# A change to a kernel

A Trainium2 kernel in raw Bass. Each change is traced through the code before it is run; then its result is given, and at the end why.

## The inputs

From the reference program:

~~~python
D_MODEL = 1024
BATCH = 1
SEQ = 256
DEPTH = 2
HEAD_DIM = 64
SCALE = HEAD_DIM ** -0.5
ROPE_THETA = 10000.0
NORM_EPS = 1e-5
BAND = 128
A_HEADS = 8
A_KV_HEADS = 2
A_GROUP = A_HEADS // A_KV_HEADS
CMP_BLOCK = 32
CMP_STRIDE = 16
CMP_HIDDEN = 256
SEL_BLOCK = 64
SEL_TOPK = 16
NSA_WINDOW = 512
NSA_QBLOCK = 64
N_BRANCH = 3
B_HEADS = 8
B_KV_HEADS = 2
B_GROUP = B_HEADS // B_KV_HEADS
B_WINDOW = 128
C_HEADS = 16
C_PATTERNS = ((128, 1), (512, 4), (2048, 16))
A_Q = A_HEADS * HEAD_DIM
A_KV = A_KV_HEADS * HEAD_DIM
A_GATES = A_HEADS * N_BRANCH
B_Q = B_HEADS * HEAD_DIM
B_KV = B_KV_HEADS * HEAD_DIM
EVEN_IN = A_Q + 6 * A_KV + A_GATES + B_Q + 2 * B_KV
EVEN_MIX = A_Q + B_Q
ODD_IN = 3 * C_HEADS * HEAD_DIM
ODD_MIX = C_HEADS * HEAD_DIM
FFN_HIDDEN = -(-8 * D_MODEL // (3 * 256)) * 256
N_EVEN = (DEPTH + 1) // 2
N_ODD = DEPTH // 2
D_HEAD = 64
GRID_W = 64
Q_BLOCK = 128
RMS_EPS = 1e-6
H_A = D_MODEL // (2 * D_HEAD)
WIN_R = 8
WIN_C = 16
H_B = D_MODEL // (2 * D_HEAD)
def setup_inputs(seed=0):
    out = dict(first_inputs(seed))
    for name, value in second_inputs(seed + 1).items():
        if name != "x":
            out[name + "_2"] = value
    return out
def setup_inputs(seed=0):
    import zlib
    import numpy as np
    out = dict(_drawn_inputs(seed))
    spreads = {}
    factors = {'attn_norm': 4.511,
     'final_norm': 2.747,
     'cmp_pe_k': 8.0,
     'cmp_pe_v': 7.512,
     'sinks': 6.771,
     'gq_a_2': 6.423,
     'gk_a_2': 6.609,
     'rpb_a_2': 3.394,
     'gq_b_2': 8.0,
     'gk_b_2': 8.0,
     'g_cq_2': 8.0,
     'g_ckv_2': 5.942,
     'gq_c_2': 8.0,
     'gk_c_2': 8.0,
     'gq_d_2': 13.576,
     'lam_q1_2': 36.768,
     'lam_k1_2': 64.0,
     'lam_q2_2': 2.699,
     'lam_k2_2': 37.957,
     'gk_d_2': 4.001,
     'g_sub_d_2': 8.0}
    for name, (base, spread) in spreads.items():
        noise = np.random.default_rng([zlib.crc32(name.encode()), seed]).standard_normal(out[name].shape)
        drawn = base * np.exp(spread * noise) if base else spread * noise
        out[name] = __import__('jax').numpy.asarray(drawn.astype(out[name].dtype))
    for name, factor in factors.items():
        out[name] = (out[name] * factor).astype(out[name].dtype)
    return out
~~~

## The kernel

This version passes the check below. Parts that the changes do not touch are left out, as marked.

~~~python
import numpy as np
import concourse.bass as bass
from concourse import mybir
from contextlib import ExitStack
F32 = mybir.dt.float32
F32R = mybir.dt.float32r
BF16 = mybir.dt.bfloat16
ALU = mybir.AluOpType
ACT = mybir.ActivationFunctionType
AX = mybir.AxisListType
P = 128
T = 256
NT = T // P
D = 1024
KT = D // P
HD = 64
SCALE = HD ** -0.5
FFN = 2816
FT = FFN // P
NEG = -1.0e30
EPS_1, EPS_2 = 1e-5, 1e-6
MLA_D = 96
LAM_INIT = 0.8 - 0.6 * float(np.exp(-0.3))
CMP = T // 16 - 1
UNIT = 1024
RING = 8
AHEAD = 4
def cut(lo, hi):
    return [(a, min(512, hi - a)) for a in range(lo, hi, 512)]
COLS = {
# ... lines 31 to 41 left out
    def chunk(name, c, tiles, width):
        per = max(k for k in (1, 2, 4, 8) if k * width <= UNIT and tiles % k == 0)
        for k in range(0, tiles, per):
            out.append((name, c, k, per, width))
    def projection(name, which=None):
# ... lines 47 to 71 left out
UNITS = stream()
FIRST, LAST = {}, {}
# ... lines 74 to 76 left out
DENSE, _d = {}, 0
# ... lines 78 to 80 left out
    DENSE[_name] = _d
    _d += _n
FILL, _f = {}, 0
# ... lines 84 to 86 left out
    FILL[_name] = _f
    _f += _n
NORM_HI = {"norm0": 0, "norm1": 4, "norm2": 8, "norm3": 12, "norm5": 16, "norm6": 20}
STAGES = ("attn0", "attn1", "attn2", "attn3")
# ... lines 91 to 96 stand in the diff
    TAB[_name] = (_c, _n)
# ... lines 98 to 106 left out
def net(nc, a, out):
    ctx = ExitStack()
    sems = {}
    def sem(name):
        if name not in sems:
            sems[name] = ctx.enter_context(nc.semaphore(name))
        return sems[name]
    BASE = 16896
    cursor = [BASE]
    def place(name, shape, dtype=F32, at=None):
        size = 2 if dtype == BF16 else 4
        for n in shape[1:]:
            size *= n
        where = cursor[0] if at is None else at
        t = nc.alloc_sbuf_tensor_at(name, shape, dtype, offset=where)
        if at is None:
            cursor[0] = where + (size + 31) // 32 * 32
        return t
    x = place("x", [P, NT, D])
    hT_hi = place("hT_hi", [P, KT, T], F32R)
    hT_lo = place("hT_lo", [P, KT, T], F32R)
# ... lines 128 to 134 left out
    gb = place("gb", [P, D])
# ... lines 136 to 138 left out
    small = place("small", [P, 736])
    w2 = place("w2", [P, 2, 192])
    pe_sb = place("pe_sb", [P, 2, 16])
    gsub = place("gsub", [P, 1])
# ... lines 143 to 148 left out
    hA = place("hA", [P, NT, D])
    tmp = place("tmp", [P, 1536])
    extra = place("extra", [P, 3584])
    reg = place("reg", [P, 24, T])
    prob_at = cursor[0]
# ... lines 154 to 156 left out
    hid_hi = place("hid_hi", [P, FT, T], F32R, at=phase_at)
# ... lines 158 to 165 stand in the diff
    TB, OB, SUM = 4, 6, 3
    tab = lambda n: table[:, TAB[n][0]:TAB[n][0] + TAB[n][1]]
    ident = tab("ident")
# ... lines 169 to 173 left out
    gain = lambda n: gains[:, GAIN[n][0]:GAIN[n][0] + GAIN[n][1]]
# ... lines 175 to 177 left out
    gT = z[:, 4608:6656].rearrange("p (k t) -> p k t", k=KT)
# ... lines 179 to 184 left out
    lo_q = extra[:, 0:1536].rearrange("p (t n) -> p t n", t=NT)
# ... lines 186 to 199 stand in the diff
    esink = small[:, 280:296].rearrange("p (h t) -> p h t", t=NT)
    lam = small[:, 296:300]
    cm, cden, cfac = small[:, 300:316], small[:, 316:332], small[:, 332:348]
    cexp = small[:, 352:592]
# ... lines 204 to 210 stand in the diff
    acc_free = [sem("acc_free_0"), sem("acc_free_1")]
    t_filled = sem("t_filled")
    t_drained = [sem("t_drained_even"), sem("t_drained_odd")]
    t_hi = sem("t_hi")
    scores_ready, max_ready, exp_ready = sem("scores_ready"), sem("max_ready"), sem("exp_ready")
    probs_ready, pv_done = sem("probs_ready"), sem("pv_done")
    mix_prod, mix_hi, mix_lo = sem("mix_prod"), sem("mix_hi"), sem("mix_lo")
    even_up, silu_ready, hid_ready = sem("even_up"), sem("silu_ready"), sem("hid_ready")
    hid32_ready, hid_hi_ready = sem("hid32_ready"), sem("hid_hi_ready")
    def unit_parts(n):
        name, c, k0, ks, w = UNITS[n]
# ... lines 222 to 237 left out
    def halves(n):
        _, _, _, ks, w = UNITS[n]
        return tuple(t[:, n % RING, 0:ks * w].rearrange("p (k n) -> p k n", k=ks) for t in (w_hi, w_lo))
# ... lines 241 to 257 left out
        w, buf, lo = {"qp": (P, z0, 0), "qr": (P, hA, 0), "bq": (P, z0, 1304), "q": (P, z1, 0), "k": (P, z1, 1024),
                      "qa": (P, z2, 0), "ka": (P, z2, 512), "qb": (P, z2, 1536), "qd": (P, z3, 416),
                      "kd": (P, z3, 928), "qc": (MLA_D, lo_q, 0), "kc": (MLA_D, hA, 0)}[kind]
        return buf[:, t, lo + i * w:lo + (i + 1) * w]
    def pair_row(stage, kind, h):
        lo = HD * (h % 2)
        return reg[lo:lo + HD, BLOCK[stage][kind, h // 2], :]
    def dup_row(stage, kind, h, like):
        lo = HD * (like % 2)
# ... lines 267 to 336 left out
    def norm_dst(stage):
        def f(buf, k):
            t, k4 = k // 2, 4 * (k % 2)
            return buf[:, k4:k4 + 4, t * P:(t + 1) * P]
        return f
# ... lines 342 to 356 stand in the diff
        chain = [0]
        def link(ins):
            chain[0] += 1
            ins.then_inc(sem("pool_chain"), 1)
            pool.wait_ge(sem("pool_chain"), chain[0])
# ... lines 362 to 369 stand in the diff
        for t in range(NT):
            pool.wait_ge(acc_free[t], DENSE["w_in_e"] + 2)
            src = z0[:, t, 512:768].rearrange("p (h d) -> p h d", d=HD)
# ... lines 373 to 383 stand in the diff
            for u in range(6):
                dr = u - 2 - half
                src = bass.AP(rp.tensor, rp.offset + (dr + 7) * 31 + 15 - 63, [[1, 64], [15 * 31, 8], [1, 64]])
                pool.dma_start(bias_na[64 * half:64 * half + 64, :, u, :], src).then_inc(sem("bias_in"), 16)
                n_bias += 16
        pool.wait_ge(sem("bias_in"), n_bias)
        for half in range(2):
# ... lines 391 to 398 left out
        pool.sem_inc(sem("bias_ready"), 1)
        power("qa", hrs[:, 0:16], hss[:, 0:16], 16)
# ... lines 401 to 415 stand in the diff
        split_to = [0]
        def split(upto):
            for u in range(split_to[0], min(upto, len(UNITS))):
                act.wait_ge(slot_full[u % RING], LANDED[u])
                if u >= RING:
                    act.wait_ge(units_used, u - RING + 1)
                size = UNITS[u][3] * UNITS[u][4]
                n.activation(w_hi[:, u % RING, 0:size], w_raw[:, u % RING, 0:size], ACT.Copy).then_inc(hi_ready, 1)
            split_to[0] = max(split_to[0], min(upto, len(UNITS)))
        def load_gain(k, wait, dst=None):
# ... lines 426 to 437 stand in the diff
                act.wait_ge(t_filled, f + 1)
                n.activation(norm_dst(stage)(hT_hi, k), ps[:, TB + f % 2, :].rearrange("p (b t) -> p b t", b=4),
                             ACT.Copy).then_inc(t_hi, 1)
# ... lines 441 to 448 left out
        def take(name, c, dst, dense=None, done=None):
# ... lines 450 to 453 left out
        def chunk(name, c, buf):
            done = LAST[name, c]
            split(done + AHEAD)
            take(name, c, (buf, *COLS[name][0][c]), done=done)
# ... lines 458 to 482 left out
        def attention(stage):
            inst, i0, f0 = INST[stage], INST0[stage], FILL[stage]
            base = next_units(stage)
            for s in range(len(inst) + LAG + 4):
# ... lines 487 to 501 left out
                if 0 <= j < len(inst) and (f0 + j) % 2 == 0:
# ... lines 503 to 507 left out
                    n.activation(probT[:, i % 2, 0:w], ps[:, TB, 0:w], ACT.Copy).then_inc(t_drained[0], 1)
                e = s - LAG - 3
                if e >= 0 and e < len(inst) and inst[e]["ends"]:
# ... lines 511 to 516 stand in the diff
                act.wait_ge(pv_done, INST0[stage] + e + 1)
# ... lines 518 to 532 left out
               .then_inc(sem("small_in"), 16)
# ... lines 534 to 540 stand in the diff
        n.activation(ident_r[:, :], ident, ACT.Copy)
        n.activation(mask_b[:, :, :], masks[:, 0:2, :], ACT.Copy)
        n.activation(logc[:, 0, :], masks[:, 2, :], ACT.Copy).then_inc(sem("narrow"), 1)
# ... lines 544 to 555 left out
        chunk("w_in_e", 4, z0)
# ... lines 557 to 574 stand in the diff
        attention("attn0")
        def projection_out(name):
# ... lines 577 to 587 stand in the diff
            chunk("w_qkv_o", c, z1)
            if 1 <= c < 5:
# ... lines 590 to 602 stand in the diff
            act.wait_ge(sem(name + "_in"), 1)
            n.activation(tmp_heads(src), src, ACT.Square).then_inc(sem(name + "_sq"), 1)
# ... lines 605 to 615 left out
        gate_chunks("w_in_e_2", (5, 6), DENSE["gate_e"])
# ... lines 617 to 623 stand in the diff
        squares("qd", heads(z3[:, :, 416:928]), 8)
        for k in range(2):
            f = FILL["lora"] + k
            act.wait_ge(t_filled, f + 1)
# ... lines 628 to 633 left out
        for c, (lo, w) in enumerate(cut(0, 768)):
# ... lines 635 to 638 left out
        for c, (lo, w) in enumerate(cut(0, 1024)):
# ... lines 640 to 647 left out
            act.wait_ge(sem(name + "_in"), 1)
# ... lines 649 to 654 left out
    def _(dve):
# ... lines 656 to 658 left out
        def link(ins):
            chain[0] += 1
            ins.then_inc(sem("dve_chain"), 1)
            dve.wait_ge(sem("dve_chain"), chain[0])
        def signal(ins, name, k=1):
            ins.then_inc(sem(name), 1)
            dve.wait_ge(sem(name), k)
        def split(upto):
            for u in range(split_to[0], min(upto, len(UNITS))):
                dve.wait_ge(hi_ready, u + 1)
                size = UNITS[u][3] * UNITS[u][4]
# ... lines 670 to 695 stand in the diff
                if f % 2:
                    dve.wait_ge(t_filled, f + 1)
# ... lines 698 to 703 left out
        def take(d, buf, lo, w, done):
            dve.wait_ge(units_used, done)
            v.tensor_copy(buf[:, 1, lo:lo + w], ps[:, 2 * (d % 2) + 1, 0:w]).then_inc(acc_free[1], 1)
        def chunk(name, c, buf):
            done = LAST[name, c]
# ... lines 709 to 725 stand in the diff
            sh = [P, NT, H, half]
# ... lines 727 to 747 left out
        def attention(stage, at_step=None):
# ... lines 749 to 805 left out
        def mix_low(stage, e):
# ... lines 807 to 818 left out
# ... lines 819 to 831 stand in the diff
        chunk("w_in_e", 1, z0)
        rotate(heads(z0[:, :, 768:896]), [kd[:, :, 4:6, 0, :], kd[:, :, 4:6, 1, :]], rope, 2, 32)
        dve.sem_inc(sem("ks_ready"), 1)
# ... lines 835 to 837 left out
        dve.sem_inc(sem("kw_ready"), 1)
        drain("prep0", range(4, 7))
# ... lines 840 to 846 stand in the diff
                    pr = slice(64 * l2, 64 * l2 + 64)
# ... lines 848 to 862 left out
        link(v.tensor_scalar(small[:, 200:248], small[:, 200:248], 1.0, None, ALU.add))
# ... lines 864 to 869 stand in the diff
# ... lines 870 to 883 left out
        link(v.tensor_reduce(out=cm, in_=ce, axis=AX.X, op=ALU.max))
# ... lines 885 to 887 left out
        link(v.tensor_reduce(out=cden, in_=ce, axis=AX.X, op=ALU.add))
# ... lines 889 to 897 left out
        f = FILL["cmp_p"]
# ... lines 899 to 915 stand in the diff
                sec = heads(z1[:, :, 512 * c:512 * c + 512])
                rotate(sec, [sec], rope_q if c < 2 else rope, 8, 32)
                dve.sem_inc(sem("qk1_ready"), 1)
# ... lines 919 to 933 stand in the diff
            sq = tmp_heads(src)
# ... lines 935 to 938 left out
        def head_scale(name, at, H, w, src, g=None):
            dve.wait_ge(sem(name + "_rstd"), 1)
# ... lines 941 to 997 left out
        dve.sem_inc(sem("kb_ready"), 1)
# ... lines 999 to 1007 stand in the diff
                link(v.tensor_tensor_reduce(out=tmp[:, 0:w], in0=z3[:, t, lo:lo + w], in1=z3[:, t, lo:lo + w],
                                            scale=1.0 / w, scalar=0.0, op0=ALU.mult, op1=ALU.add,
                                            accum_out=hss[:, 2 * t + k:2 * t + k + 1]))
        signal(v.tensor_scalar(hss[:, 0:4], hss[:, 0:4], EPS_2, None, ALU.add), "lora_ms")
        for k in range(2):
            link(v.tensor_tensor_reduce(out=tmp[:, 0:HD], in0=gain(f"lam_q{k + 1}_2"), in1=gain(f"lam_k{k + 1}_2"),
                                        scale=1.0, scalar=0.0, op0=ALU.mult, op1=ALU.add,
# ... lines 1015 to 1026 left out
        for k in range(2):
            f = FILL["lora"] + k
            dve.wait_ge(sem("lora_hi"), k + 1)
            v.tensor_tensor(lr_lo[:, 2 * k:2 * k + 2, :].rearrange("p b t -> p (b t)"), ps[:, TB + f % 2, :],
                            lr_hi[:, 2 * k:2 * k + 2, :].rearrange("p b t -> p (b t)").bitcast(F32), ALU.subtract)\
             .then_inc(t_drained[f % 2], 1)
# ... lines 1033 to 1038 stand in the diff
        chunk("w_in_o_2", 2, z3)
        head_stats("kd", 20, 8, HD, kd_)
        split(LAST["w_cq_b_2", 0] + AHEAD)
        for c, (lo, w) in enumerate(cut(0, 768)):
# ... lines 1043 to 1047 left out
        for c, (lo, w) in enumerate(cut(0, 1024)):
# ... lines 1049 to 1059 left out
        for name, src, at in (("qc", qh, 0), ("kc", kcat, 16)):
            dve.sem_inc(sem(name + "_in"), 1)
# ... lines 1062 to 1067 left out
        for src, ro, gn in ((qh, 0, "gq_c_2"), (kcat, 16, "gk_c_2")):
# ... lines 1069 to 1074 left out
            dve.sem_inc(sem("mla_ready"), 1)
        split(LAST["w_in_o_2", 5] + AHEAD)
# ... lines 1077 to 1106 stand in the diff
        def open_fill(f):
            if f >= 2:
                pe.wait_ge(t_drained[f % 2], f // 2)
        def drained(f):
            pe.wait_ge(t_drained[0], (f + 2) // 2)
            pe.wait_ge(t_drained[1], (f + 1) // 2)
        def transpose_blocks(stage, fills):
            for k in fills:
                f = FILL[stage] + k
                open_fill(f)
                for b, (kind, i) in enumerate(PREP[stage][2 * k:2 * k + 2]):
                    for t in range(NT):
                        src = source(kind, i, t)
                        ins = m.transpose(ps[0:src.shape[1], TB + f % 2, b * T + t * P:b * T + t * P + P], src, ident)
# ... lines 1121 to 1135 stand in the diff
            return m.matmul(o, lhs[0], rhs[1], start=False, stop=stop)
        def chunk(name, c, dense, lhs=(hT_hi, hT_lo), tiles=KT):
# ... lines 1138 to 1143 stand in the diff
                        pe.wait_ge(acc_free[t], dense - 1)
                    for k in range(ks):
                        kk = k0 + k
                        l = tuple(b[:, kk, t * P:(t + 1) * P] for b in lhs)
                        ins = product(ps[:, 2 * (dense % 2) + t, 0:w], l, (wh[:, k, :], wl[:, k, :]),
                                      kk == 0, kk == tiles - 1)
                ins.then_inc(units_used, 1)
# ... lines 1151 to 1179 left out
        def ffn(layer):
            for c in range(FT // 2):
                first, last = FIRST[f"gu{layer}", c], LAST[f"gu{layer}", c]
                pe.wait_ge(lo_ready, last)
                for j in (2 * c, 2 * c + 1):
# ... lines 1185 to 1187 left out
                    for gate in range(2):
                        for u in range(first, last):
                            wh, wl = halves(u)
# ... lines 1191 to 1196 stand in the diff
                            if gate and j % 2:
                                ins.then_inc(units_used, 1)
# ... lines 1199 to 1217 stand in the diff
                if s < len(inst):
# ... lines 1219 to 1264 left out
                if at_step:
                    at_step(s)
        pe.wait_ge(sem("table_in"), 16)
        from_norm(0, "norm0")
        pe.sem_inc(sem("norm0_used"), 1)
        d = DENSE["w_in_e"]
        chunk("w_in_e", 0, d)
        chunk("w_in_e", 1, d + 1)
        pe.wait_ge(sem("q0_ready"), 1)
# ... lines 1274 to 1283 left out
        for t in range(NT):
            pe.wait_ge(acc_free[t], d + 5)
        for s, name in enumerate(("cmp_k_w1", "cmp_v_w1")):
# ... lines 1287 to 1301 stand in the diff
            ins = m.matmul(ps[:, KC, 0:2 * CMP], w2[:, f, 0:128], h1k[:, f, :], start=f == 0, stop=f == 1)
        ins.then_inc(sem("kc"), 1)
        pe.wait_ge(sem("h1v"), 1)
# ... lines 1305 to 1328 left out
        drained(f)
        pe.wait_ge(sem("vc_sb"), 1)
        pe.wait_ge(sem("narrow"), 1)
# ... lines 1332 to 1339 stand in the diff
        from_norm(2, "norm2")
# ... lines 1341 to 1404 left out
        for t in range(NT):
            pe.wait_ge(acc_free[t], DENSE["gate_o"] + 4)
# ... lines 1407 to 1415 stand in the diff
        project_out("w_out_o_2", 28)
    ctx.close()
def rotation(angles, signs, scale=1.0):
# ... lines 1419 to 1432 left out
    count = (i - j <= 128).astype(int) + ((i - j) % 4 == 0) + ((i - j) % 16 == 0)
# ... lines 1434 to 1463 left out
~~~

## The check

Each version is built for the chip and then run in the instruction-level simulator with its race detector on. The run must end, and the outputs must be finite and agree with the reference within bounds. A version can fail by a data race, a semaphore race, a deadlock, NaN or inf, wrong values, a read of memory that it has not written, or a refusal by the build. The simulator fills memory that was never written with NaN and refuses most reads of bytes that still belong to an earlier tile.

## Change 1, to the kernel above

~~~diff
--- before.py
+++ after.py
@@ -91,6 +91,7 @@
 INST0 = {"attn0": 0, "attn1": 24, "attn2": 40, "attn3": 56}
 PAIR0 = {"attn0": 0, "attn1": 8, "attn2": 16, "attn3": 24}
 LAG = 2
+TAIL = 4
 TAB, _c = {}, 0
 for _name, _n in [("ident", 128), ("masks", 1152), ("cmask", 32), ("rope", 256), ("rope_q", 256), ("rope_ax", 256),
                   ("rope_mla", 128), ("rope_part", 64)]:
@@ -158,8 +159,8 @@
     hid_lo = place("hid_lo", [P, FT, T], F32R, at=phase_at + 4 * FT * T)
     silu_g = place("silu_g", [P, 2, T], at=phase_at + 8 * FT * T)
     hid32 = place("hid32", [P, 2, T], at=phase_at + 8 * FT * T + 2048)
-    bt_hi = place("bt_hi", [P, 2, 16, 2 * CMP], F32R, at=prob_at)
-    bt_lo = place("bt_lo", [P, 2, 16, 2 * CMP], F32R, at=prob_at + 3840)
+    bt_hi = place("bt_hi", [P, 2, 16, 32], F32R, at=prob_at)
+    bt_lo = place("bt_lo", [P, 2, 16, 32], F32R, at=prob_at + 4096)
     lr_hi = place("lr_hi", [P, 4, T], F32R, at=prob_at)
     lr_lo = place("lr_lo", [P, 4, T], F32R, at=prob_at + 4096)
     ps = ctx.enter_context(nc.psum_tensor("ps", [P, 8, 512], F32))
@@ -186,14 +187,17 @@
     lo_kv = extra[:, 1536:3584].rearrange("p (t n) -> p t n", t=NT)
     kcat = hA[:, :, 0:768].rearrange("p t (h d) -> p t h d", d=MLA_D)
     h1v = hA[:, 0, 512:1024].rearrange("p (f u h c) -> p f u h c", f=2, u=2, h=4)
+    h1 = tmp[0:32, 1024:1536]
     vbd = hA[:, 1, 512:1024].rearrange("p (u n) -> p u n", u=2)
     od = z[:, 0:1024].rearrange("p (h t) -> p h t", h=4)
     ones = extra[:, 0:P]
     gain_final = prob[:, 0:2, :].rearrange("p b n -> p (b n)")
     tm = lambda h, w=HD: tmp[:, 0:NT * h * w].rearrange("p (t h d) -> p t h d", t=NT, h=h)
+    odp = z[:, 0:1024].rearrange("p (f n) -> p f n", f=2)
+    od_sq = tmp[:, 512:1536].rearrange("p (f n) -> p f n", f=2)
     tmp_heads = lambda ap: tm(ap.shape[2], ap.shape[3])
     bc = lambda ap, shape: ap.to_broadcast(shape)
-    ss, ms, rstd = small[:, 0:2], small[:, 2:4], small[:, 4:6]
+    ss, ms, rstd = small[:, 0:4], small[:, 4:6], small[:, 6:8]
     halfs = small[:, 8:72]
     hss, hrs = small[:, 72:136], small[:, 136:200]
     gates = small[:, 200:248].rearrange("p (t h b) -> p t h b", t=NT, h=8)
@@ -204,7 +208,7 @@
     nsink, ldot = small[:, 592:600], small[:, 600:602]
     h1k = small[:, 604:664].rearrange("p (f n) -> p f n", f=2)
     kcT = small[:, 664:694]
-    H1, KC, VC, CS = ((2, 3), (0, 1)), 6, 7, 0
+    H1, HT, KC, VC, CS = 2, 1, 6, 7, 0
     slot_full = [sem(f"slot_full_{s}") for s in range(RING)]
     hi_ready, lo_ready = sem("hi_ready"), sem("lo_ready")
     units_used = sem("units_used")
@@ -342,15 +346,19 @@
     block = ctx.enter_context(nc.Block())
     @block.sync
     def _(sp):
-        sp.dma_start(x[:, :, :], a["x"][0].rearrange("(t p) n -> p t n", p=P)).then_inc(sem("x_in"), 16)
+        for t in range(NT):
+            sp.dma_start(x[:, t, :], a["x"][0, t * P:(t + 1) * P, :]).then_inc(sem(f"x{t}_in"), 16)
         for n in range(len(UNITS)):
             if n >= RING:
                 sp.wait_ge(units_used, n - RING + 1)
             for dst, src in unit_parts(n):
                 sp.dma_start(dst, src).then_inc(slot_full[n % RING], 16)
-        sp.wait_ge(sem("x_final"), 1)
-        sp.dma_start(out[0].rearrange("(t p) n -> p t n", p=P), x[:, :, :]).then_inc(sem("stored"), 16)
-        sp.wait_ge(sem("stored"), 16)
+        for c in range(2):
+            for t in range(NT):
+                sp.wait_ge(acc_free[t], DENSE["w_out_o_2"] + c + 1)
+                cols = slice(c * 512, c * 512 + 512)
+                sp.dma_start(out[0, t * P:(t + 1) * P, cols], x[:, t, cols]).then_inc(sem("stored"), 16)
+        sp.wait_ge(sem("stored"), 64)
     @block.gpsimd
     def _(pool):
         g = nc.gpsimd
@@ -362,8 +370,13 @@
         def power(name, o, i, n):
             pool.wait_ge(sem(name + "_ms"), 1)
             g.tensor_tensor(o, i, halfs[:, 0:n], ALU.pow).then_inc(sem(name + "_rstd"), 1)
+        def norm_power(k):
+            for t in range(NT):
+                pool.wait_ge(sem(f"norm{k}_ms"), t + 1)
+                g.tensor_tensor(rstd[:, t:t + 1], ms[:, t:t + 1], halfs[:, 0:1], ALU.pow)\
+                 .then_inc(sem(f"norm{k}_rstd"), 1)
         link(g.memset(halfs, -0.5))
-        power("norm0", rstd, ms, 2)
+        norm_power(0)
         g.memset(extra[:, 2560:3072], 0.0).then_inc(sem("zeros"), 1)
         pool.wait_ge(sem("norm0_used"), 1)
         g.memset(hA[:, :, 512:1024], 0.0).then_inc(sem("zeros"), 1)
@@ -373,11 +386,14 @@
             for c in range(2):
                 ins = g.tensor_copy(kd[:, t, 0:4, c, :], src)
         ins.then_inc(sem("cmp_dup"), 1)
-        power("norm1", rstd, ms, 2)
-        power("norm2", rstd, ms, 2)
-        power("norm3", rstd, ms, 2)
-        power("norm4", rstd, ms, 2)
-        power("norm5", rstd, ms, 2)
+        norm_power(1)
+        norm_power(2)
+        norm_power(3)
+        for t in range(NT):
+            for k in (4, 5):
+                pool.wait_ge(sem(f"norm{k}_ms"), t + 1)
+                g.tensor_tensor(rstd[:, t:t + 1], ms[:, t:t + 1], halfs[:, 0:1], ALU.pow)\
+                 .then_inc(sem(f"norm{k}_rstd"), 1)
         rp = a["rpb_a_2"]
         n_bias = 0
         for half in range(2):
@@ -401,15 +417,22 @@
         power("ka", hrs[:, 16:32], hss[:, 16:32], 16)
         power("qb", hrs[:, 32:48], hss[:, 32:48], 16)
         power("kb", hrs[:, 48:52], hss[:, 48:52], 4)
-        power("norm6", rstd, ms, 2)
+        norm_power(6)
         power("lora", hrs[:, 0:4], hss[:, 0:4], 4)
         power("qd", hrs[:, 4:20], hss[:, 4:20], 16)
         power("kd", hrs[:, 20:36], hss[:, 20:36], 16)
         power("mla", hrs[:, 0:32], hss[:, 0:32], 32)
+        pool.wait_ge(sem("gsub_ready"), 1)
+        for t in range(NT):
+            pool.wait_ge(acc_free[t], DENSE["gate_o"] + 4)
+        gd = gT[:, 4:8, :].rearrange("p (f h) t -> p f (h t)", f=2)
+        link(g.tensor_scalar(gd, gd, gsub[:, 0:1], None, ALU.mult))
+        link(g.memset(ones, 1.0))
         for hf in range(2):
-            pool.wait_ge(sem("od_ms"), hf + 1)
-            g.tensor_tensor(tmp[:, 1024:1536], tmp[:, 1024:1536], bc(halfs[:, 0:1], [P, 512]), ALU.pow)\
-             .then_inc(sem("od_rstd"), 1)
+            pool.wait_ge(mix_hi, PAIR0["attn3"] + 2 * hf + 2)
+            link(g.tensor_tensor(od_sq[:, hf, :], odp[:, hf, :], odp[:, hf, :], ALU.mult))
+            pool.sem_inc(sem("od_sq"), 1)
+        g.tensor_tensor(odp, odp, gd, ALU.mult).then_inc(sem("od_gated"), 1)
     @block.scalar
     def _(act):
         n = nc.scalar
@@ -426,12 +449,22 @@
             name, r = NORM_G[k]
             src = a[name][r:r + 1, :] if name != "final_norm" else a[name].rearrange("(o n) -> o n", o=1)
             if wait is not None:
-                act.wait_ge(sem(f"norm{wait}_h"), 2)
+                act.wait_ge(sem(f"norm{wait}_h"), 4)
             act.dma_start(gb[:, :] if dst is None else dst, src.partition_broadcast(P))\
                .then_inc(sem(f"gain{k}_in"), 16)
-        def square_sum(k):
-            act.wait_ge(sem(f"norm{k}_x"), 1)
-            n.activation(hA[:, 0, :], x[:, 0, :], ACT.Square, accum_out=ss[:, 0:1]).then_inc(sem(f"norm{k}_ss"), 1)
+        def square(k, t, c, ready, count):
+            act.wait_ge(ready, count)
+            cols = slice(c * 512, c * 512 + 512)
+            n.activation(hA[:, t, cols], x[:, t, cols], ACT.Square, scale=D ** -0.5,
+                         accum_out=ss[:, 2 * t + c:2 * t + c + 1]).then_inc(sem(f"norm{k}_ss"), 1)
+        def squares_out(name, k):
+            for c in range(2):
+                for t in range(NT):
+                    square(k, t, c, acc_free[t], DENSE[name] + c + 1)
+        def squares_down(layer, k):
+            for t in range(NT):
+                for c in range(2):
+                    square(k, t, c, acc_free[t], DENSE[f"down{layer}"] + c + 1)
         def norm_high(stage):
             for k in range(4):
                 f = FILL[stage] + k
@@ -511,6 +544,14 @@
                     mix_high(stage, e)
                 if s >= 3 and s % 2:
                     split(base + min(RING, (s - 1) // 2))
+                if stage == "attn3" and s == 16:
+                    act.wait_ge(sem("od_ms"), 2)
+                    n.activation(tmp[:, 512:1536], tmp[:, 512:1536], ACT.Sqrt).then_inc(sem("od_rms"), 1)
+                if stage == "attn3" and s in (18, 19):
+                    hf = s - 18
+                    act.wait_ge(sem("od_normed"), hf + 1)
+                    n.activation(hT_hi[:, 4 + 2 * hf:6 + 2 * hf, :].rearrange("p h t -> p (h t)"), odp[:, hf, :],
+                                 ACT.Copy).then_inc(sem("od_hi"), 1)
         def mix_high(stage, e):
             p = inst_pair(stage, e)
             if stage in ("attn0", "attn1"):
@@ -534,7 +575,9 @@
         act.dma_start(pe_sb[:, 0, :], a["cmp_pe_k"]).then_inc(sem("small_in"), 16)
         act.dma_start(pe_sb[:, 1, :], a["cmp_pe_v"]).then_inc(sem("small_in"), 16)
         act.dma_start(gsub[:, :], a["g_sub_d_2"].rearrange("o n -> n o")).then_inc(sem("small_in"), 16)
-        square_sum(0)
+        for t in range(NT):
+            for c in range(2):
+                square(0, t, c, sem(f"x{t}_in"), 16)
         split(4)
         act.wait_ge(sem("table_in"), 16)
         n.activation(ident_b[:, :], ident, ACT.Copy)
@@ -557,18 +600,11 @@
         done = LAST["cmp_k_w1", 0]
         split(done + AHEAD)
         act.wait_ge(units_used, done)
-        for f in range(2):
-            ins = n.activation(h1k[:, f, :], ps[:, H1[0][f], 0:2 * CMP], ACT.Silu)
-        ins.then_inc(sem("h1k"), 1)
+        n.activation(h1[:, 0:256], ps[0:32, H1, 0:256], ACT.Silu).then_inc(sem("h1"), 1)
         done = LAST["cmp_v_w1", 0]
         split(done + AHEAD)
         act.wait_ge(units_used, done)
-        act.wait_ge(sem("zeros"), 2)
-        for f in range(2):
-            for u in range(2):
-                ins = n.activation(h1v[:, f, u, :, 0:CMP],
-                                   bc(ps[:, H1[1][f], CMP * u:CMP * u + CMP].unsqueeze(1), [P, 4, CMP]), ACT.Silu)
-        ins.then_inc(sem("h1v"), 1)
+        n.activation(h1[:, 256:512], ps[0:32, H1 + 1, 0:256], ACT.Silu).then_inc(sem("h1"), 1)
         drain("prep0", range(8, 11))
         act.wait_ge(sem("cmp_shift"), 1)
         n.activation(cexp, cexp, ACT.Exp).then_inc(sem("cmp_exp"), 1)
@@ -577,11 +613,11 @@
             for c in range(2):
                 split(LAST[name, c] + AHEAD)
         projection_out("w_out_e")
-        square_sum(1)
+        squares_out("w_out_e", 1)
         norm_high("norm1")
         load_gain(2, 1)
         ffn(0)
-        square_sum(2)
+        squares_down(0, 2)
         norm_high("norm2")
         load_gain(3, 2)
         for c in range(6):
@@ -590,13 +626,16 @@
                 drain("prep1", range(2 * c - 2, 2 * c))
         attention("attn1")
         projection_out("w_out_o")
-        square_sum(3)
+        squares_out("w_out_o", 3)
         norm_high("norm3")
         load_gain(5, 3)
         load_gain(4, 3, dst=gain_final)
         ffn(1)
-        square_sum(4)
-        square_sum(5)
+        for t in range(NT):
+            for c in range(2):
+                square(4, t, c, acc_free[t], DENSE["down1"] + c + 1)
+            for c in range(2):
+                square(5, t, c, sem("norm4_h"), 2 * t + c + 1)
         norm_high("norm5")
         load_gain(6, 5)
         def squares(name, src, count):
@@ -617,7 +656,7 @@
         drain("prep2", range(4, 7))
         attention("attn2")
         projection_out("w_out_e_2")
-        square_sum(6)
+        squares_out("w_out_e_2", 6)
         norm_high("norm6")
         chunk("w_in_o_2", 0, z3)
         chunk("w_in_o_2", 1, z3)
@@ -670,26 +709,38 @@
                 v.tensor_tensor(w_lo[:, u % RING, 0:size], w_raw[:, u % RING, 0:size],
                                 w_hi[:, u % RING, 0:size].bitcast(F32), ALU.subtract).then_inc(lo_ready, 1)
             split_to[0] = max(split_to[0], min(upto, len(UNITS)))
-        def norm(k, eps, transposed=True, g=None):
-            link(v.tensor_tensor_reduce(out=hA[:, 1, :], in0=x[:, 1, :], in1=x[:, 1, :], scale=1.0, scalar=0.0,
-                                        op0=ALU.mult, op1=ALU.add, accum_out=ss[:, 1:2]))
-            dve.wait_ge(sem(f"norm{k}_ss"), 1)
-            signal(v.tensor_scalar(ms, ss, 1.0 / D, eps, ALU.mult, ALU.add), f"norm{k}_ms")
-            dve.wait_ge(sem(f"norm{k}_rstd"), 1)
-            dve.wait_ge(sem(f"gain{k}_in"), 16)
-            for t in range(NT):
-                dst = hA[:, t, :] if transposed else x[:, t, :]
-                v.scalar_tensor_tensor(out=dst, in0=x[:, t, :], scalar=rstd[:, t:t + 1],
-                                       in1=gb[:, :] if g is None else g, op0=ALU.mult, op1=ALU.mult)\
-                 .then_inc(sem(f"norm{k}_h"), 1)
-            dve.wait_ge(sem(f"norm{k}_h"), 2)
-        def norm_low(stage):
-            for k in range(4):
-                f = FILL[stage] + k
-                dve.wait_ge(t_hi, NORM_HI[stage] + k + 1)
-                dst = norm_dst(stage)
-                v.tensor_tensor(dst(hT_lo, k), ps[:, TB + f % 2, :].rearrange("p (b t) -> p b t", b=4),
-                                dst(hT_hi, k).bitcast(F32), ALU.subtract).then_inc(t_drained[f % 2], 1)
+        def stats(k, t, eps, pieces):
+            dve.wait_ge(sem(f"norm{k}_ss"), pieces)
+            v.scalar_tensor_tensor(out=ms[:, t:t + 1], in0=ss[:, 2 * t:2 * t + 1], scalar=eps,
+                                   in1=ss[:, 2 * t + 1:2 * t + 2], op0=ALU.add, op1=ALU.add)\
+             .then_inc(sem(f"norm{k}_ms"), 1)
+        def scale(k, t, q, dst=None, g=None):
+            dve.wait_ge(sem(f"norm{k}_rstd"), t + 1)
+            if t == 0 and q == 0:
+                dve.wait_ge(sem(f"gain{k}_in"), 16)
+            cols = slice(q * 512, q * 512 + 512)
+            v.scalar_tensor_tensor(out=(hA if dst is None else dst)[:, t, cols], in0=x[:, t, cols],
+                                   scalar=rstd[:, t:t + 1], in1=(gb if g is None else g)[:, cols],
+                                   op0=ALU.mult, op1=ALU.mult).then_inc(sem(f"norm{k}_h"), 1)
+        def low(stage, k):
+            f = FILL[stage] + k
+            dve.wait_ge(t_hi, NORM_HI[stage] + k + 1)
+            dst = norm_dst(stage)
+            v.tensor_tensor(dst(hT_lo, k), ps[:, TB + f % 2, :].rearrange("p (b t) -> p b t", b=4),
+                            dst(hT_hi, k).bitcast(F32), ALU.subtract).then_inc(t_drained[f % 2], 1)
+        def norm_first(k, eps, pieces):
+            stats(k, 0, eps, pieces)
+            scale(k, 0, 0)
+            scale(k, 0, 1)
+        def norm_second(k, eps):
+            stage = f"norm{k}"
+            stats(k, 1, eps, 4)
+            low(stage, 0)
+            scale(k, 1, 0)
+            low(stage, 1)
+            scale(k, 1, 1)
+            low(stage, 2)
+            low(stage, 3)
         def drain(stage, fills):
             for k in fills:
                 f = FILL[stage] + k
@@ -709,17 +760,22 @@
             split(done + AHEAD)
             take(DENSE[name] + c, buf, *COLS[name][0][c], done)
             wait_taken(name, c + 1)
-        def add_residual(name, k, done):
-            for t in range(NT):
-                for c in range(2):
-                    d = DENSE[name] + c
-                    if t == 0:
-                        dve.wait_ge(units_used, done[c])
-                    v.tensor_tensor(x[:, t, c * 512:c * 512 + 512], x[:, t, c * 512:c * 512 + 512],
-                                    ps[:, 2 * (d % 2) + t, :], ALU.add).then_inc(acc_free[t], 1)
-                dve.wait_ge(acc_free[t], DENSE[name] + 2)
-                if t == 0 and k is not None:
-                    dve.sem_inc(sem(f"norm{k}_x"), 1)
+        def add(name, t, c):
+            d = DENSE[name] + c
+            cols = slice(c * 512, c * 512 + 512)
+            v.tensor_tensor(x[:, t, cols], x[:, t, cols], ps[:, 2 * (d % 2) + t, :], ALU.add)\
+             .then_inc(acc_free[t], 1)
+        def added(name, t):
+            dve.wait_ge(acc_free[t], DENSE[name] + 2)
+        def add_down(layer, t):
+            name = f"down{layer}"
+            if t == 0:
+                dve.wait_ge(sem("down_first"), layer + 1)
+            else:
+                dve.wait_ge(units_used, LAST[name, FT - 1])
+            add(name, t, 0)
+            add(name, t, 1)
+            added(name, t)
         def rotate(src, dst_list, rt_, H, half):
             t_ = tm(H, 2 * half)
             cos, sin = rt_[:, :, 0, :], rt_[:, :, 1, :]
@@ -819,13 +875,11 @@
             dve.wait_ge(mix_hi, p + 1)
             k = mix_tile(stage, p)
             v.tensor_tensor(hT_lo[:, k, :], src, hT_hi[:, k, :].bitcast(F32), ALU.subtract).then_inc(mix_lo, 1)
-        dve.wait_ge(sem("x_in"), 16)
-        dve.sem_inc(sem("norm0_x"), 1)
-        norm(0, EPS_1)
+        norm_first(0, EPS_1, 2)
+        norm_second(0, EPS_1)
         split(4)
         dve.wait_ge(sem("narrow"), 1)
         link(v.tensor_tensor(logc[:, 1, :], masks[:, 2, :], logc[:, 0, :].bitcast(F32), ALU.subtract))
-        norm_low("norm0")
         chunk("w_in_e", 0, z0)
         rotate(heads(z0[:, :, 0:512]), [heads(hA[:, :, 0:512])], rope_q, 8, 32)
         dve.sem_inc(sem("q0_ready"), 1)
@@ -840,7 +894,8 @@
         dve.wait_ge(t_drained[0], (FILL["prep0"] + 6 + 1) // 2)
         dve.wait_ge(t_drained[1], (FILL["prep0"] + 6) // 2)
         dve.wait_ge(sem("small_in"), 96)
-        bt32 = tmp[:, 0:960].rearrange("p (s l n) -> p s l n", s=2, l=16)
+        bt32 = tmp[:, 0:1024].rearrange("p (s l n) -> p s l n", s=2, l=16)
+        link(v.memset(tmp[:, 0:1024], 0.0))
         for s in range(2):
             for u in range(2):
                 for l2 in range(2):
@@ -864,6 +919,16 @@
         link(v.reciprocal(small[:, 200:248], small[:, 200:248]))
         split(LAST["cmp_v_w1", 0])
         drain("prep0", range(8, 11))
+        dve.wait_ge(sem("h1_T"), 1)
+        dve.wait_ge(sem("zeros"), 2)
+        for f in range(2):
+            ins = v.tensor_copy(h1k[:, f, :], ps[:, HT, 32 * f:32 * f + 2 * CMP])
+        ins.then_inc(sem("h1k"), 1)
+        for f in range(2):
+            for u in range(2):
+                lo = 64 + 32 * f + CMP * u
+                ins = v.tensor_copy(h1v[:, f, u, :, 0:CMP], bc(ps[:, HT, lo:lo + CMP].unsqueeze(1), [P, 4, CMP]))
+        ins.then_inc(sem("h1v"), 1)
         dve.wait_ge(sem("kc"), 1)
         v.tensor_scalar(kcT, ps[:, KC, 0:2 * CMP], SCALE, None, ALU.mult).then_inc(sem("kc_sb"), 1)
         dve.wait_ge(sem("vc"), 1)
@@ -899,17 +964,27 @@
         dve.wait_ge(t_filled, f + 1)
         v.tensor_copy(pcT.rearrange("p u q -> p (u q)"), ps[:, TB + f % 2, :]).then_inc(t_drained[f % 2], 1)
         attention("attn0")
-        def projection_out(name, k):
-            split(LAST[name, 0] + AHEAD)
+        def projection_out(name, index, k, eps):
             split(LAST[name, 1] + AHEAD)
-            add_residual(name, k, [LAST[name, c] for c in range(2)])
-        projection_out("w_out_e", 1)
-        norm(1, EPS_1)
-        norm_low("norm1")
+            dve.wait_ge(units_used, LAST[name, 0])
+            for t in range(NT):
+                add(name, t, 0)
+            dve.wait_ge(sem("out_first"), index)
+            add(name, 0, 1)
+            if k is not None:
+                added(name, 0)
+                norm_first(k, eps, 3)
+            dve.wait_ge(units_used, LAST[name, 1])
+            add(name, 1, 1)
+            if k is not None:
+                added(name, 1)
+                norm_second(k, eps)
+        projection_out("w_out_e", 1, 1, EPS_1)
         ffn(0)
-        add_residual("down0", 2, [LAST["down0", FT - 1]] * 2)
-        norm(2, EPS_1)
-        norm_low("norm2")
+        add_down(0, 0)
+        norm_first(2, EPS_1, 2)
+        add_down(0, 1)
+        norm_second(2, EPS_1)
         for c in range(6):
             chunk("w_qkv_o", c, z1)
             if c < 4:
@@ -919,15 +994,18 @@
             if 1 <= c < 5:
                 drain("prep1", range(2 * c - 2, 2 * c))
         attention("attn1")
-        projection_out("w_out_o", 3)
-        norm(3, EPS_1)
-        norm_low("norm3")
+        projection_out("w_out_o", 2, 3, EPS_1)
         ffn(1)
-        add_residual("down1", 4, [LAST["down1", FT - 1]] * 2)
-        norm(4, EPS_1, transposed=False, g=gain_final)
-        dve.sem_inc(sem("norm5_x"), 1)
-        norm(5, EPS_2)
-        norm_low("norm5")
+        for t in range(NT):
+            add_down(1, t)
+            stats(4, t, EPS_1, 2 * t + 2)
+            scale(4, t, 0, dst=x, g=gain_final)
+            scale(4, t, 1, dst=x, g=gain_final)
+            if t == 0:
+                dve.wait_ge(sem("norm4_h"), 2)
+                norm_first(5, EPS_2, 2)
+        dve.wait_ge(sem("norm4_h"), 4)
+        norm_second(5, EPS_2)
         def head_stats(name, at, H, w, src):
             dve.sem_inc(sem(name + "_in"), 1)
             dve.wait_ge(sem(name + "_sq"), 1)
@@ -999,9 +1077,7 @@
         split(LAST["w_in_e_2", 6] + AHEAD)
         drain("prep2", range(4, 7))
         attention("attn2")
-        projection_out("w_out_e_2", 6)
-        norm(6, EPS_2)
-        norm_low("norm6")
+        projection_out("w_out_e_2", 3, 6, EPS_2)
         chunk("w_in_o_2", 0, z3)
         for t in range(NT):
             for k, (lo, w) in enumerate(((0, 256), (256, 128))):
@@ -1033,6 +1109,7 @@
         link(v.tensor_scalar(gain("gq_c_2"), gain("gq_c_2"), float(MLA_D) ** -0.5, None, ALU.mult))
         link(v.tensor_scalar(gain("gq_d_2"), gain("gq_d_2"), SCALE, None, ALU.mult))
         link(v.tensor_scalar(gsub[:, :], gsub[:, :], 1.0 - LAM_INIT, None, ALU.mult))
+        dve.sem_inc(sem("gsub_ready"), 1)
         head_scale("qd", 4, 8, HD, qd_, gain("gq_d_2"))
         rotate(qd_[:, :, :, 0:16], [qd_[:, :, :, 0:16]], rope_part, 8, 8)
         dve.sem_inc(sem("qd_ready"), 1)
@@ -1077,30 +1154,22 @@
         drain("prep3", range(4, 12))
         def sub_norm(s):
             for hf in range(2):
-                if s == 14 + 2 * hf:
+                if s == 12 + 3 * hf:
+                    dve.wait_ge(sem("od_sum"), hf + 1)
+                    v.tensor_scalar(od_sq[:, hf, :], ps[:, SUM, :], 1.0 / P, EPS_2, ALU.mult, ALU.add)\
+                     .then_inc(sem("od_ms"), 1)
+                if s == 17 + hf:
+                    dve.wait_ge(sem("od_rms"), 1)
+                    link(v.reciprocal(od_sq[:, hf, :], od_sq[:, hf, :]))
                     if hf == 0:
-                        dve.wait_ge(mix_hi, PAIR0["attn3"] + 4)
-                        link(v.memset(ones, 1.0))
-                    o_ = od[:, 2 * hf:2 * hf + 2, :]
-                    sq = tmp[:, 512:1024].rearrange("p (h t) -> p h t", h=2)
-                    signal(v.tensor_tensor(sq, o_, o_, ALU.mult), "od_sq", hf + 1)
-                if s == 15 + 2 * hf:
-                    dve.wait_ge(sem("od_sum"), hf + 1)
-                    var = tmp[:, 1024:1536]
-                    signal(v.tensor_scalar(var, ps[:, SUM, :], 1.0 / P, EPS_2, ALU.mult, ALU.add), "od_ms", hf + 1)
-                    dve.wait_ge(sem("od_rstd"), hf + 1)
-                    o_ = od[:, 2 * hf:2 * hf + 2, :].rearrange("p h t -> p (h t)")
-                    g_ = gT[:, 4 + 2 * hf:6 + 2 * hf, :].rearrange("p h t -> p (h t)")
-                    link(v.tensor_tensor(var, var, o_, ALU.mult))
-                    link(v.scalar_tensor_tensor(out=o_, in0=var, scalar=gsub[:, 0:1], in1=g_, op0=ALU.mult,
-                                                op1=ALU.mult))
-                    hi_ = hT_hi[:, 4 + 2 * hf:6 + 2 * hf, :].rearrange("p h t -> p (h t)")
-                    lo_ = hT_lo[:, 4 + 2 * hf:6 + 2 * hf, :].rearrange("p h t -> p (h t)")
-                    link(v.tensor_copy(hi_, o_))
-                    signal(v.tensor_tensor(lo_, o_, hi_.bitcast(F32), ALU.subtract), "od_done", hf + 1)
+                        dve.wait_ge(sem("od_gated"), 1)
+                    signal(v.tensor_tensor(odp[:, hf, :], odp[:, hf, :], od_sq[:, hf, :], ALU.mult), "od_normed", hf + 1)
+                if s == 19 + hf:
+                    dve.wait_ge(sem("od_hi"), hf + 1)
+                    hi_, lo_ = (b[:, 4 + 2 * hf:6 + 2 * hf, :].rearrange("p h t -> p (h t)") for b in (hT_hi, hT_lo))
+                    v.tensor_tensor(lo_, odp[:, hf, :], hi_.bitcast(F32), ALU.subtract).then_inc(sem("od_done"), 1)
         attention("attn3", sub_norm)
-        projection_out("w_out_o_2", None)
-        dve.sem_inc(sem("x_final"), 1)
+        projection_out("w_out_o_2", 4, None, None)
     @block.tensor
     def _(pe):
         m = nc.tensor
@@ -1121,15 +1190,21 @@
                 ins.then_inc(t_filled, 1)
         def from_norm(k, stage):
             for t in range(NT):
-                pe.wait_ge(sem(f"norm{k}_h"), t + 1)
                 for q in range(2):
+                    pe.wait_ge(sem(f"norm{k}_h"), 2 * t + q + 1)
                     f = FILL[stage] + 2 * t + q
                     open_fill(f)
                     for b in range(4):
                         kt = 4 * q + b
                         ins = m.transpose(ps[:, TB + f % 2, b * P:b * P + P], hA[:, t, kt * P:(kt + 1) * P], ident)
                     ins.then_inc(t_filled, 1)
-            drained(FILL[stage] + 3)
+            drained(FILL[stage] + 2)
+            late[0] = FILL[stage] + 3
+        late = [None]
+        def tile_ready(kk):
+            if kk >= 4 and late[0] is not None:
+                drained(late[0])
+                late[0] = None
         def product(o, lhs, rhs, start, stop):
             m.matmul(o, lhs[1], rhs[0], start=start, stop=False)
             m.matmul(o, lhs[0], rhs[0], start=False, stop=False)
@@ -1138,6 +1213,7 @@
             for u in range(FIRST[name, c], LAST[name, c]):
                 pe.wait_ge(lo_ready, u + 1)
                 _, _, k0, ks, w = UNITS[u]
+                tile_ready(k0 + ks - 1)
                 wh, wl = halves(u)
                 for t in range(NT):
                     if k0 == 0 and dense >= 2:
@@ -1191,6 +1267,7 @@
                             lo = 256 * gate + P * (j % 2)
                             for k in range(2):
                                 kk = UNITS[u][2] + k
+                                tile_ready(kk)
                                 ins = product(ps[:, g % 4, T * gate:T * gate + T],
                                               (wh[:, k, lo:lo + P], wl[:, k, lo:lo + P]),
                                               (hT_hi[:, kk, :], hT_lo[:, kk, :]), kk == 0, kk == KT - 1)
@@ -1199,19 +1276,26 @@
                     if j % 2 == 0:
                         ins.then_inc(even_up, 1)
             d = DENSE[f"down{layer}"]
-            for j in range(FT):
+            def down(j, t):
                 u = FIRST[f"down{layer}", j]
                 pe.wait_ge(lo_ready, u + 1)
-                if j == 0:
-                    pe.wait_ge(hid_ready, (layer + 1) * FT)
                 wh, wl = halves(u)
                 for half in range(2):
-                    for t in range(NT):
-                        cols = slice(half * 512, half * 512 + 512)
-                        l = tuple(b[:, j, t * P:(t + 1) * P] for b in (hid_hi, hid_lo))
-                        ins = product(ps[:, 2 * ((d + half) % 2) + t, :], l, (wh[:, 0, cols], wl[:, 0, cols]),
-                                      j == 0, j == FT - 1)
+                    cols = slice(half * 512, half * 512 + 512)
+                    l = tuple(b[:, j, t * P:(t + 1) * P] for b in (hid_hi, hid_lo))
+                    ins = product(ps[:, 2 * ((d + half) % 2) + t, :], l, (wh[:, 0, cols], wl[:, 0, cols]),
+                                  j == 0, j == FT - 1)
+                return ins
+            pe.wait_ge(hid_ready, (layer + 1) * FT)
+            for j in range(FT - TAIL):
+                for t in range(NT):
+                    ins = down(j, t)
                 ins.then_inc(units_used, 1)
+            for j in range(FT - TAIL, FT):
+                ins = down(j, 0)
+            ins.then_inc(sem("down_first"), 1)
+            for j in range(FT - TAIL, FT):
+                down(j, 1).then_inc(units_used, 1)
         def attention(stage, at_step=None):
             inst, i0, f0 = INST[stage], INST0[stage], FILL[stage]
             for s in range(len(inst) + LAG + 1):
@@ -1287,15 +1371,19 @@
             for u in range(FIRST[name, 0], LAST[name, 0]):
                 pe.wait_ge(lo_ready, u + 1)
                 wh, wl = halves(u)
-                for f in range(2):
-                    for k in range(4):
-                        l = UNITS[u][2] + k
-                        cols = slice(f * P, f * P + P)
-                        ins = product(ps[:, H1[s][f], 0:2 * CMP], (wh[:, k, cols], wl[:, k, cols]),
-                                      (bt_hi[:, s, l, :], bt_lo[:, s, l, :]), l == 0, l == 15)
+                for k in range(4):
+                    l = UNITS[u][2] + k
+                    ins = product(ps[0:32, H1 + s, 0:256], (bt_hi[:, s, l, :], bt_lo[:, s, l, :]),
+                                  (wh[:, k, :], wl[:, k, :]), l == 0, l == 15)
                 ins.then_inc(units_used, 1)
         pe.wait_ge(sem("b_ready"), 1)
         transpose_blocks("prep0", range(8, 11))
+        pe.wait_ge(sem("h1"), 2)
+        for s in range(2):
+            for f in range(2):
+                lo = 32 * (2 * s + f)
+                ins = m.transpose(ps[:, HT, lo:lo + 32], h1[:, 256 * s + P * f:256 * s + P * f + P], ident[0:32, 0:32])
+        ins.then_inc(sem("h1_T"), 1)
         pe.wait_ge(sem("h1k"), 1)
         pe.wait_ge(sem("small_in"), 96)
         for f in range(2):
@@ -1332,8 +1420,21 @@
         attention("attn0")
         def project_out(name, pairs):
             pe.wait_ge(mix_lo, pairs)
-            for c in range(2):
-                chunk(name, c, DENSE[name] + c)
+            chunk(name, 0, DENSE[name])
+            d = DENSE[name] + 1
+            for t in range(NT):
+                pe.wait_ge(acc_free[t], d - 1)
+                for u in range(FIRST[name, 1], LAST[name, 1]):
+                    pe.wait_ge(lo_ready, u + 1)
+                    wh, wl = halves(u)
+                    for k in range(2):
+                        kk = UNITS[u][2] + k
+                        l = tuple(b[:, kk, t * P:(t + 1) * P] for b in (hT_hi, hT_lo))
+                        ins = product(ps[:, 2 * (d % 2) + t, :], l, (wh[:, k, :], wl[:, k, :]), kk == 0, kk == KT - 1)
+                    if t:
+                        ins.then_inc(units_used, 1)
+                if t == 0:
+                    ins.then_inc(sem("out_first"), 1)
         project_out("w_out_e", 8)
         from_norm(1, "norm1")
         ffn(0)
@@ -1407,9 +1508,11 @@
         drained(FILL["prep3"] + 11)
         def sub_norm(s):
             for hf in range(2):
-                if s == 14 + 2 * hf:
+                if s == 11 + 3 * hf:
                     pe.wait_ge(sem("od_sq"), hf + 1)
-                    m.matmul(ps[:, SUM, :], ones[:, :], tmp[:, 512:1024], start=True, stop=True)\
+                    if hf:
+                        pe.wait_ge(sem("od_ms"), 1)
+                    m.matmul(ps[:, SUM, :], ones[:, :], od_sq[:, hf, :], start=True, stop=True)\
                      .then_inc(sem("od_sum"), 1)
         attention("attn3", sub_norm)
         pe.wait_ge(sem("od_done"), 2)
~~~

### Trace

1. The diff in order.
 - `TAIL = 4`. `bt_hi`/`bt_lo` grow from 30 to 32 columns, 4096 bytes each at `prob_at`.
 - New views: `h1` (tmp 1024:1536), `odp` (z 0:1024), `od_sq` (tmp 512:1536). `ss` has 4 columns; `ms` is 4:6, `rstd` 6:8.
 - `H1, HT` become PSUM banks 2, 3 and 1.
 - Sync: x loads per row tile; stores per quarter, gated on `acc_free`.
 - Pool: `norm_power` per t; gate product, `ones` and squares of od move here.
 - Scalar: `square` per (t, c); Silu into `h1`; Sqrt and od high part in attn3.
 - Vector: `stats`, `scale`, `low`, split residual adds, h1 copies, new `sub_norm`.
 - Tensor: `from_norm` counts `norm_h` per half and ends with `drained(FILL+2)`, the rest deferred to `tile_ready`; `down` tail, `project_out`, compression and `sub_norm` reorder.

2. Small columns: `ss` 0:4, `ms` 4:6, `rstd` 6:8, `halfs` from 8. Disjoint. `bt_lo` starts at 4096 = 2·16·32·4. `lr_hi` has the same 4096 split.

3. Norm arithmetic. Square with `scale=D ** -0.5` sums x²/D over 512 columns; `stats` forms (ss0 + eps) + ss1, so the mean plus eps survives. Counts: norm0 and the down norms go t0c0, t0c1, t1c0, t1c1, so `pieces` 2 covers t0. `squares_out` goes t0c0, t1c0, t0c1, t1c1, so 3 covers t0. All match.

4. Does norm5 overwrite norm4's statistics too early? Vector: stats(4,0) at `norm4_ss` 2, scale to x, wait `norm4_h` 2, then stats(5,0) at `norm5_ss` 2. Scalar runs 4t0, then 5t0 after `norm4_h` 1 and 2. Pool runs (4,0), (5,0), (4,1), (5,1), the same order. Pool rewrites rstd[0] only after `norm5_ms`, which follows the `norm4_h` 2 wait. This closes.

5. Deadlock in the interleaved norm? PE fills 0 and 1 need `norm_h` 1 and 2. Scalar finishes four squares, then raises `t_hi`. Vector runs stats(1), low 0, scale(1,0), low 1, scale(1,1), low 2, low 3. Fill 2 needs `norm_h` 3 and low 0; fill 3 needs `norm_h` 4 and low 1. Each is earlier in Vector's order. No cycle.

6. What did the removed `drained(FILL[stage] + 3)` cover? With f = FILL+3 and FILL["norm0"] taken as 0 (the table's lines are left out), it waited for `t_drained[0]` ≥ 2 and `t_drained[1]` ≥ 2: fills 0 to 3 all drained, hence all transposes complete. `drained(FILL + 2)` waits for `t_drained[0]` ≥ 2 and `t_drained[1]` ≥ 1. Fill 3 is not covered. For the matmuls, `tile_ready(kk)` restores it: a chunk reaching kk ≥ 4 calls `drained(late[0])`. But after which other reader? For q = 1 the destination is tiles 4 to 7, so kk < 4 needs only fills 0 and 2. Matmul use closes.

7. What else followed that wait? The next line is `pe.sem_inc(sem("norm0_used"), 1)`. Pool answers with `pool.wait_ge(sem("norm0_used"), 1)` and `g.memset(hA[:, :, 512:1024], 0.0)`. Fill 3 is t = 1, q = 1: four transposes reading `hA[:, 1, 512:1024]`, the very bytes set to zero. Is the increment behind their completion? It is a stand-alone increment, not attached to a transpose. The Trainium skill's PSUM page says a sequencer-only increment waits only for earlier instructions to be dispatched, so it can fire while a matmul is in flight. The wait before it concerns low(2), i.e. fill 2.

8. Another path to Pool? The `t_filled` of fill 3 is seen by Scalar, then low(3) on Vector. Pool's waits before the memset are `norm0_ms` 1 and 2, which precede scale(1, 0) in Vector's order, hence precede fill 2 even. No acquired semaphore follows fill 3. Overlap in time: scale(1,1) releases fill 3; low(2) needs only the earlier fill 2 and Scalar's copy, so it can end while fill 3 runs. A write of zeros against an unordered read follows, both as ordering and as a possible wrong h.

9. `h1` in tmp 1024:1536: Scalar writes it after `units_used`. `bt32` takes tmp 0:1024 and is zeroed first, so the two pad columns per l are written. Rows 0 to 29 are used; `ident[0:32, 0:32]` fits 32 rows. Bank HT = 1, columns 0 to 127, is read by Vector after `h1_T`; the two lots of 32 columns per s match `32 * f` and `64 + 32 * f`. PE has waited `acc_free` at d + 5 for those banks.

10. FFN tail: units 0 to 17 signal after both t; 18 to 21 run t0, then t1. Vector's add of t0 waits `down_first`, t1 waits `LAST`. The ring holds 8 units against 4 held back. Banks for t0 and t1 differ (2·(d%2)+t). `project_out` c = 1 works alike, with its `out_first` count 1 to 4 matching `index`.

11. Stores: x quarter (c, t) after `acc_free[t]` at DENSE + c + 1; four stores make 64. The increment rides on the add itself.

12. attn3: Pool now clears `ones` (extra 0:128) after `acc_free` at `gate_o` + 4, where Vector earlier waited `mix_hi` at PAIR0 + 4. `lo_q`, the source of the qc transposes, starts at extra 0. Whether those transposes precede the gate drains is in left-out lines; no verdict rests here. Sqrt on Scalar, reciprocal on Vector and `od_hi` follow their semaphores: `od_ms` 2 at s = 15, Sqrt at 16, reciprocal at 17 and 18, copy at 18 and 19, low at 19 and 20. SUM is rewritten only after `od_ms` 1.

13. Weighing: step 7 stands on every schedule as a missing order between PE's fill 3 reads and Pool's memset, very early in the run. Step 12 is only a possibility of the same class. Counts and arithmetic elsewhere agree. The forecast is a data race on `hA[:, 1, 512:1024]`. The remaining doubt is whether the checker treats the stand-alone increment on the tensor queue as ordered after the transposes before it.

Verdict before the run: it fails with a data race (chance of passing: 30 in 100).

### Result

The version failed with a data race.

~~~text
RaceCondition: Single-core race (core 0)
WRITE(hA_71) without proper synchronization with prior op READ(hA_71) which is PE instruction #13, but this WRITE is only synchronized with PE instructions through #12.
Prior Instruction I-4918 :  PE Matmult wait:S[t_drained_odd]>=1 out=[dt.float32@ps_set+2560:[[4096, 128], [1, 128]]] in=[dt.float32@table_55_set:[[2272, 128], [1, 128]], dt.float32@hA_71_set+1536:[[2048, 128], [1, 128]]] start_tensor_calc=True stop_tensor_calc=True is_transpose=True tile_size=(128, 128) tile_position=(0, 0) 
Current Instruction I-721 :  PL Memset wait:S[norm0_used]>=1 out=[dt.float32@hA_71_set+512:[[2048, 128], [1024, 2], [1, 512]]] mode=Const constant=0  update:S[zeros]++1
~~~

## Trying a fix

Step 7 found it: PE #13 is a fill 3 transpose reading `hA` from column 512 of row tile 1, and I-721 is Pool's memset behind `norm0_used`. The increment must follow fill 3's drain, which `tile_ready` awaits inside chunk 0.

~~~diff
--- before.py
+++ after.py
@@ -1351,7 +1351,7 @@
         pe.wait_ge(sem("table_in"), 16)
         from_norm(0, "norm0")
-        pe.sem_inc(sem("norm0_used"), 1)
         d = DENSE["w_in_e"]
         chunk("w_in_e", 0, d)
+        pe.sem_inc(sem("norm0_used"), 1)
         chunk("w_in_e", 1, d + 1)
         pe.wait_ge(sem("q0_ready"), 1)
~~~

Chunk 0 reaches tiles 4 to 7, so `drained(late[0])` has waited for fill 3 before the increment, and the deferred wait survives. Pool clears `hA` later, but its next wait already needs two drained chunks, so no cycle appears. Two risks remain: a left-out line that needs `zeros` sooner, and a second race hidden by this early stop, above all the earlier clearing of `ones` over `lo_q` from step 12. Chance of passing: 66 in 100.

The patched version failed with a data race.

~~~text
RaceCondition: Single-core race (core 0)
WRITE(extra_73) without proper synchronization with prior op READ(extra_73) which is DVE instruction #1010, but this WRITE is only synchronized with DVE instructions through #1006.
Prior Instruction I-4663 : DVE TensorTensor wait:S[dve_chain]>=181 out=[dt.float32@tmp_72_set:[[1536, 128], [32, 16], [1, 16]]] in=[dt.float32@extra_73_set+80:[[3584, 128], [96, 16], [1, 16]], dt.float32@table_55_set+2112:[[2272, 128], [64, 2], [0, 8], [1, 16]]] op=AluOpType.mult 
Current Instruction I-915 :  PL Memset wait:S[pool_chain]>=34 out=[dt.float32@extra_73_set:[[3584, 128], [1, 128]]] mode=Const constant=1065353216  update:S[pool_chain]++1
~~~

### A second try, on top of the first

The first fault is gone, and another one that it hid now shows. I-915 is Pool's `link(g.memset(ones, 1.0))`, which writes extra 0:128. The prior read, I-4663, is DVE #1010: 16 columns from 80 of rows 96 wide, so the end of query heads in `lo_q`, likely within a left-out `rotate`. Pool is ordered behind DVE only through #1006. The change put the memset behind `gsub_ready` and `acc_free` at `gate_o` + 4; neither follows the work on `lo_q`. Formerly Vector cleared `ones` after `mix_hi`. A repair needs an order behind both this read and the qc transposes on PE. PE starts attn3 after `drained(FILL["prep3"] + 11)`, so the first loop wait on `mix_hi`, a result of that attention, supplies both, still before `od_sq`.

~~~diff
--- before.py
+++ after.py
@@ -428,7 +428,8 @@
         gd = gT[:, 4:8, :].rearrange("p (f h) t -> p f (h t)", f=2)
         link(g.tensor_scalar(gd, gd, gsub[:, 0:1], None, ALU.mult))
-        link(g.memset(ones, 1.0))
         for hf in range(2):
             pool.wait_ge(mix_hi, PAIR0["attn3"] + 2 * hf + 2)
+            if hf == 0:
+                link(g.memset(ones, 1.0))
             link(g.tensor_tensor(od_sq[:, hf, :], odp[:, hf, :], odp[:, hf, :], ALU.mult))
             pool.sem_inc(sem("od_sq"), 1)
~~~

The memset now follows a pair of attn3, hence every qc fill and the rotation before it, and precedes the `od_sq` increment that PE awaits before reading `ones`. No wait or count is added, and only Pool waits for the memset's own increment, so no cycle arises. What remains is code the run has not reached: Pool's squares in `tmp`, the product in place over `odp`, and the quarter stores. Their counts agree, but left-out uses of `tmp` leave some doubt. Chance of passing: 77 in 100.

The patched version passed the check.

The run confirms that both races are gone for the checker; the patched version was not run on a chip. The last patch cures the second fault: `ones` is written behind attn3's first pairs. It gives up setting `ones` before attn3, as the first patch gave up clearing `hA` while chunk 0's matmuls are being issued. That the late read lies in `rotate`, and that PE's qc fills follow it, were guesses at left-out lines.

## Why change 1 failed

Before the change, `drained(FILL[stage] + 3)` protected the increment of `norm0_used`. The deciding rule is the Trainium skill's PSUM page: a sequencer-only increment waits for dispatch, not completion. A chip would be exposed too: zeros could reach the transposes; not run.

For `ones`, the rule is that a wait orders only what precedes its increment. Vector's own `link` waits and the wait for `mix_hi` protected `lo_q` before.

The trace in hindsight. The forecast was right. Steps 6 to 8 decided it, and they hold. Step 6 guessed FILL["norm0"] as 0; the message's bank 5 and `t_drained_odd` ≥ 1 fit that.

The result settles step 13's doubt: the checker does not take the stand-alone increment as ordered after fill 3's transposes. Step 12's doubt, `ones` overwritten with 1.0 while `lo_q` may still be read, rested on left-out lines. The first try's run confirmed it as a race, though the reader named was Vector, not the qc transposes that the step had in mind. The patched version writes `ones` after `mix_hi` at PAIR0 + 2, and that move alone separates the second run from the first.

To carry over. When a wait at the end of a helper is weakened because its main consumer now waits later, list every statement after the helper that relied on it, above all a stand-alone semaphore increment that hands a buffer to another engine. When a write moves to another engine, list every earlier read and write of those bytes that the old engine's waits kept ahead of it.
